# A change to a kernel

A Trainium2 kernel in raw Bass. Each change is traced through the code before it is run; then its result is given, and at the end why.

## The inputs

From the reference program:

~~~python
D_MODEL = 1024
BATCH = 1
SEQ = 1024
DEPTH = 2
POOL_WINDOWS = (2, 4, 8, 16)
N_POOL_GROUPS = 4
POOL_GROUP = D_MODEL // N_POOL_GROUPS
HEAD_DIM = 64
N_HEADS = D_MODEL // HEAD_DIM
N_KV_HEADS = 4
GROUP_SIZE = N_HEADS // N_KV_HEADS
N_BRANCH = 3
CMP_LEN = 32
CMP_STRIDE = 16
CMP_HIDDEN = 4 * HEAD_DIM
SLC_LEN = 64
N_SEL = 4
WINDOW = 256
Q_BLOCK = 128
FORCED_SCORE = 1.0e4
N_BUCKETS = 32
MAX_DISTANCE = 128
D_FF = (7 * D_MODEL) // 2
N_EXPERTS = 8
TOP_K = 2
EPS = 1e-6
NEG = -1e30
TINY = 1e-30
kernel_name = "yoco_pool_nsa_moe_hybrid"
_drawn_inputs = setup_inputs
def setup_inputs(seed: int = 0) -> dict:
    key = jax.random.key(seed)
    ks = iter(jax.random.split(key, 32))
    f32 = jnp.float32
    def nrm(shape, fan_in):
        return jax.random.normal(next(ks), shape, f32) * (fan_in ** -0.5)
    def gain(shape):
        return 1.0 + 0.05 * jax.random.normal(next(ks), shape, f32)
    n_a = DEPTH // 2
    n_b = DEPTH - n_a
    n_dense = (DEPTH + 1) // 2
    n_moe = DEPTH // 2
    HD = N_HEADS * HEAD_DIM
    return {
        "x": jax.random.normal(next(ks), (BATCH, SEQ, D_MODEL), f32),
        "rel_bias": 0.5 * jax.random.normal(next(ks), (N_BUCKETS, N_HEADS), f32),
        "norm_mix": gain((DEPTH, D_MODEL)),
        "norm_ffn": gain((DEPTH, D_MODEL)),
        "pool_w": nrm((n_a, N_POOL_GROUPS, POOL_GROUP, POOL_GROUP), POOL_GROUP),
        "pool_scale": gain((n_a, D_MODEL)),
        "norm_kv": gain((D_MODEL,)),
        "w_kv": nrm((D_MODEL, 2 * N_BRANCH * N_KV_HEADS * HEAD_DIM), D_MODEL),
        "g_k": gain((N_BRANCH, HEAD_DIM)),
        "cmp_pos": 0.1 * jax.random.normal(next(ks), (2, CMP_LEN, HEAD_DIM), f32),
        "cmp_w1": nrm((2, CMP_LEN * HEAD_DIM, CMP_HIDDEN), CMP_LEN * HEAD_DIM),
        "cmp_w2": nrm((2, CMP_HIDDEN, HEAD_DIM), CMP_HIDDEN),
        "w_qg": nrm((n_b, D_MODEL, HD + N_BRANCH * N_HEADS), D_MODEL),
        "g_q": gain((n_b, HEAD_DIM)),
        "w_o": nrm((n_b, HD, D_MODEL), HD),
        "ffn_wg": nrm((n_dense, D_MODEL, D_FF), D_MODEL),
        "ffn_wu": nrm((n_dense, D_MODEL, D_FF), D_MODEL),
        "ffn_wd": nrm((n_dense, D_FF, D_MODEL), D_FF),
        "router": nrm((n_moe, D_MODEL, N_EXPERTS), D_MODEL),
        "moe_wg": nrm((n_moe, N_EXPERTS, D_MODEL, D_FF), D_MODEL),
        "moe_wu": nrm((n_moe, N_EXPERTS, D_MODEL, D_FF), D_MODEL),
        "moe_wd": nrm((n_moe, N_EXPERTS, D_FF, D_MODEL), D_FF),
    }
def setup_inputs(seed=0):
    import zlib
    import numpy as np
    out = dict(_drawn_inputs(seed))
    spreads = {}
    factors = {'norm_kv': 2.702, 'g_k': 4.384, 'g_q': 4.023}
    for name, (base, spread) in spreads.items():
        noise = np.random.default_rng([zlib.crc32(name.encode()), seed]).standard_normal(out[name].shape)
        drawn = base * np.exp(spread * noise) if base else spread * noise
        out[name] = __import__('jax').numpy.asarray(drawn.astype(out[name].dtype))
    for name, factor in factors.items():
        out[name] = (out[name] * factor).astype(out[name].dtype)
    return out
~~~

## The kernel

This version passes the check below. Parts that the changes do not touch are left out, as marked.

~~~python
import concourse.bass as bass
from concourse import mybir
from contextlib import ExitStack, contextmanager
F32, F32R, I32, U32 = mybir.dt.float32, mybir.dt.float32r, mybir.dt.int32, mybir.dt.uint32
ALU, ACT, AX = mybir.AluOpType, mybir.ActivationFunctionType, mybir.AxisListType
SEQ, TILES, EPS = 1024, 8, 1e-6
N_GRP, GRP = 4, 256
N_EXP = 8
N_HEADS, N_KV, DH = 16, 4, 64
N_BUCKETS = 32
# ... lines 11 to 18 stand in the diff
    ROUTE_AT[_name] = (ROUTE_CONSTS, _len)
    ROUTE_CONSTS += _len
@contextmanager
def phase_semaphores(nc):
    taken = []
    def new(name):
        taken.append(nc.alloc_semaphore(name))
# ... lines 26 to 29 left out
P = 128
D = 1024
KT = D // P
FF = 3584
MT = FF // P
GROUP = 2
NG = MT // GROUP
# ... lines 37 to 43 stand in the diff
        def sb(n, shape, dt=F32):
            return ctx.enter_context(nc.sbuf_tensor(f"{name}_{n}", shape, dt))
        def sem(n):
            return new_semaphore(f"{name}_{n}")
        stage, gu_raw = sb("stage", [P, CAP, D]), [sb(f"gu_raw{r}", [P, 2 * D]) for r in range(4)]
        s_gu_loaded = [sem(f"gu_loaded{r}") for r in range(4)]
# ... lines 50 to 52 left out
        ids = sb("ids", [P, CAP], mybir.dt.uint32)
        gu_hi = [sb(f"gu_hi{s}", [P, 2, KT, P], F32R) for s in range(2)]
        gu_lo = [sb(f"gu_lo{s}", [P, 2, KT, P], F32R) for s in range(2)]
        wd_raw = [sb(f"wd_raw{s}", [P, GROUP, D]) for s in range(2)]
        wd_hi = [sb(f"wd_hi{s}", [P, GROUP, D], F32R) for s in range(2)]
        wd_lo = [sb(f"wd_lo{s}", [P, GROUP, D], F32R) for s in range(2)]
        act_gate = [sb(f"act_gate{s}", [P, CAP * P]) for s in range(2)]
        hid = [sb(f"hid{s}", [P, CAP * P]) for s in range(2)]
        hid_hi = [sb(f"hid_hi{s}", [P, GROUP, CAP * P], F32R) for s in range(2)]
        hid_lo = [sb(f"hid_lo{s}", [P, GROUP, CAP * P], F32R) for s in range(2)]
        ht_hi = sb("ht_hi", [P, KT, CAP * P], F32R)
        ht_lo = sb("ht_lo", [P, KT, CAP * P], F32R)
        yacc = sb("yacc", [P, CAP, D])
# ... lines 66 to 71 left out
        s_silu, s_hid, s_hhi, s_hlo = sem("silu_done"), sem("hid_done"), sem("hid_hi_done"), sem("hid_lo_done")
        s_yready, s_yadded = sem("y_ready"), sem("y_added")
        s_ring_done = sem("ring_done")
        s_zeroed, s_stored, s_store_seen = sem("yacc_zeroed"), sem("y_stored"), sem("store_seen")
        s_ids, s_rows, s_hid_zeroed = sem("ids_loaded"), sem("rows_loaded"), sem("hid_zeroed")
        s_hid_tr, s_row_weights, s_last_seen = sem("hid_turned"), sem("row_weights"), sem("last_seen")
        s_tr, s_tr_hi, s_tr_lo = sem("tr_done"), sem("tr_hi_done"), sem("tr_lo_done")
        block = ctx.enter_context(nc.Block())
        def job_count(eng):
            return eng.value_load(n_jobs, min_val=2, max_val=MAX_JOBS)
        def field(eng, j, f, lo, hi):
            return eng.value_load(jobs[0:1, bass.ds(j * E_REC + f, 1)], min_val=lo, max_val=hi)
        def each_job(eng, body):
# ... lines 85 to 100 stand in the diff
                with eng.If(count == 0):
                    eng.nop()
                with eng.Else():
                    end = eng.value_load(jobs[0:1, WIDTH_ENDS_AT + c:WIDTH_ENDS_AT + c + 1], min_val=0, max_val=MAX_JOBS)
                    first = 0
                    if c + 1 < len(widths):
                        first = eng.value_load(jobs[0:1, WIDTH_ENDS_AT + c + 1:WIDTH_ENDS_AT + c + 2], min_val=0, max_val=MAX_JOBS)
                    with eng.Fori(first, end) as j:
                        body(j, widths[c])
                eng.nop()
        @block.sync
        def _(sp):
            def source(j):
                return field(sp, j, 0, 0, wd.shape[0] // FF - 1)
            def load_gate_up(ws, j, n, r, first=False):
# ... lines 116 to 118 left out
                sp.dma_start(gu_raw[r][:, :], wgu[bass.ds((ws * MT + tile) * P, P), :]).then_inc(s_gu_loaded[r], 16)
# ... lines 120 to 125 left out
            sp.wait_ge(s_rows, 16 * CAP)
# ... lines 127 to 145 left out
            for r in range(2, RING):
                sp.wait_ge(s_gu_loaded[r], gu_load_count(ended, r, r))
                sp.sem_inc(s_ring_done, 1)
        @block.gpsimd
        def _(pool):
            def clear():
                for b in range(2):
                    pool.memset(hid_hi[b][:, :, :].bitcast(F32), 0.0).then_inc(s_hid_zeroed, 1)
                    pool.memset(hid_lo[b][:, :, :].bitcast(F32), 0.0).then_inc(s_hid_zeroed, 1)
            def fetch(j):
# ... lines 156 to 161 stand in the diff
                pool.wait_ge(s_tr, j * KT + KT)
                fetch(j + 1)
                base = field(pool, j, 1, 0, last_base)
                def tile_done(t, tiles):
                    unit = 12 // tiles
                    pool.wait_ge(s_yadded, j * 24 * NG + (24 * NG + unit * (2 * t + 2)))
                    pool.sem_inc(s_store_seen, 1)
                put(pool, j, base, yacc, s_stored, per_height, tile_done)
                pool.wait_ge(s_stored, j * (16 * stores) + 16 * stores)
                pool.sem_inc(s_store_seen, 1)
            each_job(pool, store_job)
        @block.scalar
        def _(act):
            def tr_hi(j1):
                for k in range(KT):
                    act.wait_ge(s_tr, j1 * KT + (k + 1))
                    act.copy(ht_hi[:, k, :], ps[k % 4][:, 0:CAP * P]).then_inc(s_tr_hi, 1)
# ... lines 179 to 186 left out
            def one_job(j, W):
                def job(W):
# ... lines 189 to 195 left out
                    def hidhi(N, Q, s, b):
                        act.wait_ge(s_yready, Q * 24 + 24)
                        if W == P:
                            act.wait_ge(s_hid_tr, N + 1)
                            act.copy(hid_hi[b][:, s, 0:W], up_ps[s][:, 0:W]).then_inc(s_hhi, 1)
                        else:
                            act.wait_ge(s_hid, N + 3)
                            act.copy(hid_hi[b][:, s, 0:W], hid[s][:, 0:W]).then_inc(s_hhi, 1)
                    def wdhi(q, b):
                        Q = j * NG + q
                        act.wait_ge(s_wd_loaded[b], j * (8 * NG) + (q - b) * 8 + 16)
                        act.wait_ge(s_yready, Q * 24 + 24)
                        act.copy(wd_hi[b][:, :, :], wd_raw[b][:, :, :]).then_inc(s_wd_hi, 1)
# ... lines 209 to 237 left out
        def _(dve):
            dve.sem_inc(s_hid, 2)
            dve.sem_inc(s_yadded, 24)
            dve.sem_inc(s_gu_lo, 2)
            dve.sem_inc(s_wd_lo, 2)
            dve.sem_inc(s_hlo, 2)
            def tr_lo(j1):
                for k in range(KT):
                    dve.wait_ge(s_tr_hi, j1 * KT + (k + 1))
                    dve.tensor_tensor(ht_lo[:, k, :], ps[k % 4][:, 0:CAP * P], ht_hi[:, k, :], ALU.subtract).then_inc(s_tr_lo, 1)
            def split(j, n, s, r):
                dve.wait_ge(s_gu_hi, j * MT + n + 1)
                dve.tensor_tensor(gu_lo[s][:, :, :, :].rearrange("p a k c -> p (a k c)"), gu_raw[r][:, :],
                                  gu_hi[s][:, :, :, :].rearrange("p a k c -> p (a k c)"), ALU.subtract).then_inc(s_gu_lo, 1)
            split(0, 0, 0, 0)
            tr_lo(0)
            split(0, 1, 1, 1)
# ... lines 255 to 261 stand in the diff
                        dve.wait_ge(s_gu, N + 3)
                        dve.tensor_tensor(hid[s][:, 0:W], act_gate[s][:, 0:W],
# ... lines 264 to 269 stand in the diff
                        dve.wait_ge(s_wd_hi, j * NG + q + 1)
                        dve.tensor_tensor(wd_lo[b][:, :, :], wd_raw[b][:, :, :], wd_hi[b][:, :, :], ALU.subtract).then_inc(s_wd_lo, 1)
                    def add_y(q):
                        dve.wait_ge(s_zeroed, j + 1)
                        for u in range(2 * tiles):
                            t, h = u // 2, u % 2
                            dve.wait_ge(s_yready, (j * NG + q) * 24 + (48 + unit * (u + 1)))
                            dve.wait_ge(s_yadded, (j * NG + q) * 24 + unit * (u + 1))
                            part = yacc[:, t, h * 512:(h + 1) * 512]
                            dve.scalar_tensor_tensor(out=part, in0=y_ps[u % 4][:, :], scalar=row_weights[1][:, t:t + 1], in1=part,
                                                     op0=ALU.mult, op1=ALU.add).then_inc(s_yadded, unit)
                    def post_and_split(m, s, b, r, first=False):
                        product(j * MT + m, s)
                        if W == P and not first:
                            hidlo(j * MT + (m - 1), 1 - s, b if s else 1 - b)
                        split(j, m + 2, s, r % RING)
                        if W > P:
                            hidlo(j * MT + m, s, b)
# ... lines 288 to 294 stand in the diff
                    post_and_split(1, 1, 0, 3)
                    with dve.Fori(0, NG // 2 - 1) as it:
                        m = it * 4
                        post_and_split(m + 2, 0, 1, 0)
                        wdlo(it * 2 + 1, 1)
                        add_y(it * 2)
# ... lines 301 to 316 left out
        def _(pe):
            pe.sem_inc(s_gu, 2)
            pe.sem_inc(s_yready, 48)
            def transpose_rows(j1):
                pe.wait_ge(s_rows, j1 * 16 * CAP + 16 * CAP)
                for k in range(KT):
                    if k >= 4:
                        pe.wait_ge(s_tr_lo, j1 * KT + (k - 3))
                    for t in range(CAP):
                        last = pe.transpose(ps[k % 4][:, t * P:(t + 1) * P], stage[:, t, k * P:(k + 1) * P], ident)
                    last.then_inc(s_tr, 1)
# ... lines 328 to 334 stand in the diff
                        pe.wait_ge(s_hid, N + 1)
                        if W == P:
                            pe.wait_ge(s_gu_hi, N + 1)
                            rows_by_weights(n, s)
                            return
                        pe.wait_ge(s_gu_lo, N + 3)
                        for half, (out, done) in enumerate(((gate_ps[s], s_gate), (up_ps[s], s_gu))):
# ... lines 342 to 347 left out
                    def rows_by_weights(n, s):
# ... lines 349 to 355 left out
                        for half, done in enumerate((s_gate, s_gu)):
                            pe.matmul(both[:, half, :], ht_hi[:, KT - 1, 0:P], gu_lo[s][:, half, KT - 1, :],
                                      start=False, stop=(half == 1)).then_inc(done, 1)
                    def turn_hidden(n, s):
                        N = j * MT + n
                        pe.wait_ge(s_hid, N + 3)
                        pe.wait_ge(s_hlo, N + 1)
                        pe.transpose(up_ps[s][:, 0:P], hid[s][:, 0:P], ident).then_inc(s_hid_tr, 1)
# ... lines 364 to 367 left out
                    def down(q, b):
                        Q = j * NG + q
                        pe.wait_ge(s_hlo, Q * 2 + 4)
                        pe.wait_ge(s_wd_lo, Q + 3)
                        for u in range(2 * tiles):
# ... lines 373 to 381 stand in the diff
                                                 start=False, stop=(a == GROUP - 1))
                            last.then_inc(s_yready, unit)
                    pe.wait_ge(s_tr_lo, j * KT + KT)
                    for n in range(4):
                        tile(n, n % 2, first=(n == 0))
# ... lines 387 to 395 left out
                    if W == P:
                        turn_hidden(MT - 1, 1)
                        pe.wait_ge(s_hlo, j * MT + MT + 2)
                    else:
                        pe.sem_inc(s_hid_tr, MT)
# ... lines 401 to 405 left out
class Chain:
    def __init__(self, eng, sem, base):
        self.eng, self.sem, self.base, self.n = eng, sem, base, 0
    def step(self, instruction):
        self.n += 1
        instruction.then_inc(self.sem, 1)
        self.eng.wait_ge(self.sem, self.base + self.n)
# ... lines 413 to 427 left out
def pool_mixer(nc, x, gain_mix, gain_ffn, pool_scale, pool_w, bands, x_mid, h_rows, h_parts, identity, ident,
               k_gains, k_gain_dram, rel_bias, onehot, vec_dram, ffn_wgu, gu_raw, s_gu_loaded):
    NB1, NK = N_BUCKETS + 1, (2 * N_KV + 1) * DH
    with ExitStack() as ctx:
        new_semaphore = ctx.enter_context(phase_semaphores(nc))
        def sb(n, shape, dt=F32):
            return ctx.enter_context(nc.sbuf_tensor(f"pool_{n}", shape, dt))
# ... lines 435 to 452 left out
        s_small, s_gains, s_table, s_neg, s_product, s_vec_mm, s_vec_made, s_stored = (
# ... lines 454 to 461 left out
        def rows(dram, i):
            return dram[i * P:(i + 1) * P, :]
        @block.sync
        def _(sp):
            sp.dma_start(xt[0][:, :], rows(x, 0)).then_inc(s_x[0], 16)
            sp.dma_start(g_mix[:, :], broadcast_rows(gain_mix, D)).then_inc(s_g_mix, 16)
            sp.dma_start(band[:, :, :, :], bands).then_inc(s_band, 16)
            sp.dma_start(xt[1][:, :], rows(x, 1)).then_inc(s_x[1], 16)
            sp.dma_start(w[:, :, :, :], pool_w.rearrange("g (k p) d -> p g k d", p=P)).then_inc(s_w, 16)
            sp.dma_start(xt[2][:, :], rows(x, 2)).then_inc(s_x[2], 16)
            sp.dma_start(g_scale[:, :], broadcast_rows(pool_scale, D)).then_inc(s_g_scale, 16)
            sp.dma_start(g_ffn[:, :], broadcast_rows(gain_ffn, D)).then_inc(s_g_ffn, 16)
            for i in range(3, TILES):
                sp.dma_start(xt[i][:, :], rows(x, i)).then_inc(s_x[i], 16)
# ... lines 476 to 479 left out
            sp.dma_start(ident, identity).then_inc(s_small, 16)
            for i in range(TILES):
                sp.wait_ge(s_mid, i + 1)
                sp.dma_start(rows(x_mid, i), mid[i % 3][:, :]).then_inc(s_mid_out[i % 3], 16)
# ... lines 484 to 486 left out
            sp.dma_start(k_gain_dram, gk[:, :]).then_inc(s_stored, 16)
            sp.wait_ge(s_vec_made, len(spans))
            sp.dma_start(vec_dram, vec[:, :]).then_inc(s_stored, 16)
            sp.wait_ge(s_small, 16)
            sp.wait_ge(s_stored, 32)
# ... lines 492 to 494 left out
        def _(pool):
            pool.memset(minus_half[:, :], -0.5).then_inc(s_half, 1)
            pool.wait_ge(s_half, 1)
            def rstd(n, rs, ss, i, sums_made, done):
                pool.wait_ge(sums_made, i + 1)
                pool.sem_inc(s_seen, 1)
# ... lines 501 to 540 left out
        def _(dve):
# ... lines 542 to 553 left out
            def row_parts(i):
# ... lines 555 to 558 left out
                dve.tensor_tensor(t1, late_first, first, ALU.subtract).then_inc(s_parts, 1)
                dve.tensor_tensor(t3, late_second, late_first, ALU.subtract).then_inc(s_parts, 1)
                dve.wait_ge(s_parts, 4 * i + 1)
                dve.tensor_tensor(t2, late_second, t1, ALU.subtract).then_inc(s_parts, 1)
                dve.wait_ge(s_parts, 4 * i + 3)
                dve.tensor_tensor(t4, second, t2, ALU.subtract).then_inc(s_parts, 1)
# ... lines 565 to 621 left out
def dense_ffn(nc, h_rows, h_parts, gu_raw, s_gu_loaded, wgu, wd, hid_parts, wd_parts, x_mid, x1, ident, next_loads, x_parts, row_sums, row_scales,
              normed, s_x1_out):
    W = 512
# ... lines 625 to 631 left out
    with ExitStack() as ctx:
        new_semaphore = ctx.enter_context(phase_semaphores(nc))
        def sb(stack, n, shape, dt=F32):
            return stack.enter_context(nc.sbuf_tensor(f"ffn_{n}", shape, dt))
# ... lines 636 to 657 left out
        hid = quarter[0].rearrange("p a (h n) -> p a h n", n=W)
# ... lines 659 to 678 left out
        def weights(n, p):
            if p in SUM_NO:
                return w_sum[p][:, :]
            at = {1: 0, 2: 1, 4: 3}[p]
            return gu_raw[n % 2][:, at * W:(at + 1) * W]
        def row_part(p, i):
            if p in h_parts:
                return h_parts[p][:, i, :]
            tile, at = {1: (0, 0), 2: (0, W), 3: (4, W)}[p]
# ... lines 688 to 696 left out
        def pair_stored(eng, q):
            eng.wait_ge(s_hid_out[q % 2], 48 * (q // 2 + 1))
# ... lines 699 to 701 left out
        def _(sp):
            def load_gate_up(n):
# ... lines 704 to 706 left out
                sp.dma_start(gu_raw[n % 2], wgu[n * P:(n + 1) * P, :]).then_inc(s_gu_loaded[n % 2], 16)
            def load_down(q):
# ... lines 709 to 712 left out
                sp.dma_start(wd_raw, wd[2 * q * P:(2 * q + 2) * P, :].rearrange("(a p) (h n) -> p a h n", p=P, n=W)).then_inc(s_wd_loaded, 16)
# ... lines 714 to 716 left out
            def store_hidden(q):
                sp.wait_ge(s_hid_1, 2 * q + 2)
                sp.wait_ge(s_hid_2, 2 * q + 2)
                sp.dma_start(hid_rows[q // 2, q % 2][:, 0, :], hid[:, 0, 0, :]).then_inc(s_hid_out[q % 2], 16)
                sp.dma_start(hid_rows[q // 2, q % 2][:, 1:3, :], hid[:, 1, :, :]).then_inc(s_hid_out[q % 2], 16)
# ... lines 722 to 871 left out
        def _(dve):
            def rows_lo(kind):
                for u, p, i in units()[4 * kind:4 * kind + 4]:
                    dve.wait_ge(s_h_hi, u + 1)
                    part = (slice(None), slice(None), slice(i * P, (i + 1) * P))
                    dve.tensor_tensor(h_lo[p][part], turn_bank(u), h_hi[p][part], ALU.subtract).then_inc(s_h_lo, 1)
            def last_row_parts(which):
                first, second, late_first, late_second = (h_rows[:, t, at:at + W] for t in (3, 7) for at in (0, W))
                t1, t2, t3, t4 = (h_parts[p][:, 3, :] for p in (5, 6, 7, 4))
                for p in which:
# ... lines 882 to 884 left out
                    dve.tensor_tensor(to, of, less, ALU.subtract).then_inc(s_last_part[p], 1)
            def weights_lo(n, p):
                dve.wait_ge(s_whi[p], n + 1)
                dve.tensor_tensor(w_lo[p][:, :, :].rearrange("p k n -> p (k n)"), weights(n, p),
                                  w_hi[p][:, :, :].rearrange("p k n -> p (k n)"), ALU.subtract).then_inc(s_wlo[p], 1)
# ... lines 890 to 1055 left out
        def _(pe):
# ... lines 1057 to 1080 left out
            def down(x):
# ... lines 1082 to 1090 left out
                for t, a in [(t, a) for t in range(4) for a in range(2)] if last_chunk else [(t, a) for a in range(2) for t in range(4)]:
                    out, rows = down_banks(n)[t][:, :], slice(t * P, (t + 1) * P)
# ... lines 1093 to 1110 left out
def project_heads(nc, h_rows, xt_lo, w_kvq, w_gate, k_gain, ident, qkv, kt_dram, qt_dram, gates, raw, w_lo1,
# ... lines 1112 to 1116 left out
    with ExitStack() as ctx:
        new_semaphore = ctx.enter_context(phase_semaphores(nc))
        def sb(n, shape, dt=F32):
            return ctx.enter_context(nc.sbuf_tensor(f"kvq_{n}", shape, dt))
# ... lines 1121 to 1145 left out
        s_hsq, s_hsum, s_hrs, s_scaled, s_norm, s_hhi, s_hlo, s_htr, s_tout_made = (
# ... lines 1147 to 1152 left out
        def rows(dram, i):
# ... lines 1154 to 1167 left out
        def _(sp):
# ... lines 1169 to 1180 left out
            side = 0
# ... lines 1182 to 1236 left out
        def _(act):
# ... lines 1238 to 1258 left out
            def square_heads(n):
# ... lines 1260 to 1263 left out
                cols = head_count(n) * DH
# ... lines 1265 to 1418 left out
        def _(pe):
# ... lines 1420 to 1451 left out
            def multiply_gates(half):
                tiles = slice(4 * half, 4 * half + 4)
# ... lines 1454 to 1486 left out
def compress_keys(nc, zrow, first_w1, pos, w1, w2, kc_gain, ident, kct, vc, gates, load_q):
    NBL = 64
    with ExitStack() as ctx:
        new_semaphore = ctx.enter_context(phase_semaphores(nc))
        def sb(n, shape, dt=F32):
            return ctx.enter_context(nc.sbuf_tensor(f"cmp_{n}", shape, dt))
# ... lines 1493 to 1655 left out
def attend(nc, qkv, kt_dram, qt, load_q, s_q, ot, s_ot_out, kt, kct, vc, gates, win, cmpb, sel_const, row_valid, ident, ot_dram, first_sum, shared,
           p_slc, first_out_weights):
    with ExitStack() as ctx:
        new_semaphore = ctx.enter_context(phase_semaphores(nc))
        def sb(n, shape, dt=F32):
            return ctx.enter_context(nc.sbuf_tensor(f"att_{n}", shape, dt))
        def sem(n):
            return new_semaphore(f"att_{n}")
        R = N_HEADS // N_KV
        NBL, NSB = 64, 16
# ... lines 1666 to 1783 left out
        def _(act):
            def copy_pt(m):
# ... lines 1786 to 1788 left out
                rows = NBL if m in first_pt else P
# ... lines 1790 to 1834 left out
        def _(dve):
# ... lines 1836 to 1838 left out
            def scale_of(k):
# ... lines 1840 to 1844 left out
                at, c = (4 * g + b // 2) * 3 + 1, slice(k % 8, k % 8 + 2)
                chain.step(dve.reciprocal(sums[:, c], sums[:, c]))
                dve.tensor_tensor(scale[:, c], gates[:, i, at:at + 2], sums[:, c], ALU.mult).then_inc(s_scale, 1)
# ... lines 1848 to 1863 left out
            def cmp_less(i):
                pc = p_cmp[i % 2]
                dve.tensor_tensor(pc[:, :, :], pc[:, :, :], bc(c_min[:, :], NBL), ALU.subtract).then_inc(s_cready, 1)
# ... lines 1867 to 1896 left out
            def select_blocks(i):
# ... lines 1898 to 1901 left out
                dve.tensor_scalar(sel[i % 2][:, :, :], pick[:, :, :], 1.0, NEG, ALU.subtract, ALU.mult).then_inc(s_sel, 1)
# ... lines 1903 to 1935 left out
            for i in range(TILES):
                for g in range(N_KV):
                    u = 4 * i + g
                    for b in range(8):
# ... lines 1940 to 1949 left out
                        if i + 1 < TILES:
                            at = 8 * g + b
# ... lines 1952 to 1972 left out
        def _(pe):
# ... lines 1974 to 2019 left out
            def values(m):
# ... lines 2021 to 2028 left out
                rows = NBL if branch == "cmp" else P
# ... lines 2030 to 2044 left out
            for kind, x, y in order:
# ... lines 2046 to 2053 left out
                waiting = (x - 1, y) if kind == "unit" and x else None
# ... lines 2055 to 2059 left out
def project_out(nc, ot_rows, w_o, x1, gain, router_gain, router, ident, x2_rows, h_rows, consts, before, token_ids, jobs, slot_ids, slot_to,
# ... lines 2061 to 2063 left out
    NR, NW = MAX_JOBS + 1, len(JOB_WIDTHS)
    with ExitStack() as ctx:
        new_semaphore = ctx.enter_context(phase_semaphores(nc))
        def sb(n, shape, dt=F32):
            return ctx.enter_context(nc.sbuf_tensor(f"out_{n}", shape, dt))
# ... lines 2069 to 2085 left out
        top, hit, low, rest = sb("top", [P, 2, TILES]), sb("hit", [P, N_EXP]), sb("low", [P, 1]), sb("rest", [P, N_EXP])
# ... lines 2087 to 2093 left out
        left, above = sb("left", [P, N_EXP, LONGEST]), sb("above", [P, NW, E3])
        level, height, code, key, order = (sb(n, [P, E3]) for n in ("level", "height", "code", "key", "order"))
        square, at = sb("square", [P, E3, E3]), sb("at", [P, NR, E3])
# ... lines 2097 to 2112 left out
        def rows(dram, i):
# ... lines 2114 to 2118 left out
        def _(sp):
# ... lines 2120 to 2126 left out
            def load_x(i):
                if i >= 2:
                    sp.wait_ge(s_x2, 2 * (i - 1))
                sp.dma_start(xt[i % 2][:, :], rows(x1, i)).then_inc(s_x[i % 2], 16)
# ... lines 2131 to 2146 left out
            for i in range(TILES):
                sp.wait_ge(s_x2, 2 * (i + 1))
                sp.dma_start(rows(x2_rows, i), x2[i % 3][:, :]).then_inc(s_x2_out[i % 3], 16)
# ... lines 2150 to 2153 left out
                sp.dma_start(rows(h_rows, i), ht[i % 2][:, :]).then_inc(s_h_out[i % 2], 16)
# ... lines 2155 to 2159 left out
        def _(pool):
            pool.memset(minus_half[:, :], -0.5).then_inc(s_half, 1)
            pool.memset(ones[:, :], 1.0).then_inc(s_one, 1)
            pool.memset(jobs[:, :], 0).then_inc(s_spare, 1)
            pool.memset(slot_ids[:, SLOT_TILES:SLOT_TILES + LONGEST], 0).then_inc(s_spare, 1)
            pool.memset(slot_to[:, SLOT_TILES:SLOT_TILES + LONGEST], SEQ).then_inc(s_spare, 1)
            pool.memset(slot_weights[:, SLOT_TILES:SLOT_TILES + LONGEST], 0.0).then_inc(s_spare, 1)
# ... lines 2167 to 2181 left out
            for i in range(TILES):
                pool.wait_ge(s_sq, i + 1)
                pool.sem_inc(s_seen, 1)
# ... lines 2185 to 2229 left out
        def _(dve):
            chain = Chain(dve, s_chain, 0)
            def weights_lo(n):
# ... lines 2233 to 2235 left out
                dve.tensor_tensor(w_lo[part], w_raw[n][:, :, :], w_hi[part], ALU.subtract).then_inc(s_wlo, 1)
            def rows_lo(i):
                dve.wait_ge(s_othi, i + 1)
                dve.tensor_tensor(ot_lo[i % 2][:, :, :], ot[i % 2][:, :, :], ot_hi[i % 2][:, :, :], ALU.subtract).then_inc(s_otlo, 1)
            def do(out, a, b, op):
                chain.step(dve.tensor_tensor(out, a, b, op))
# ... lines 2242 to 2256 left out
            def choose(i):
                logits = l_ps
                dve.wait_ge(s_l, i + 1)
                def best(values, choice):
                    reduce(top[:, choice, i:i + 1], values, ALU.max)
                    chain.step(dve.scalar_tensor_tensor(out=hit[:, :], in0=values, scalar=top[:, choice, i:i + 1], in1=const("down"),
                                                        op0=ALU.is_equal, op1=ALU.mult))
                    reduce(low[:, :], hit[:, :], ALU.max)
                    chain.step(dve.tensor_scalar(chosen[:, i, choice, :], hit[:, :], low[:, 0:1], None, ALU.is_equal))
                best(logits, 0)
                chain.step(dve.scalar_tensor_tensor(out=rest[:, :], in0=chosen[:, i, 0, :], scalar=LOWEST, in1=logits,
                                                    op0=ALU.mult, op1=ALU.add))
                best(rest[:, :], 1)
                dve.tensor_tensor(both[:, i, :], chosen[:, i, 0, :], chosen[:, i, 1, :], ALU.add).then_inc(s_both, 1)
                dve.wait_ge(s_both, i + 1)
                dve.tensor_tensor(ahead[:, i + 1, :], ahead[:, i, :].bitcast(F32), both[:, i, :].bitcast(F32), ALU.add).then_inc(s_ahead, 1)
                dve.tensor_tensor(apart[:, i:i + 1], top[:, 1, i:i + 1], top[:, 0, i:i + 1], ALU.subtract).then_inc(s_apart, 1)
                dve.wait_ge(s_ahead, i + 1)
            def place_rows(i):
                dve.wait_ge(s_pos, i + 1)
                dve.tensor_tensor(place[:, :], pos_ps, const("base"), ALU.add).then_inc(s_taken, 1)
# ... lines 2278 to 2289 left out
                dve.tensor_tensor(gate_lo[:, i, :], weights[:, i, :], gate_hi[:, i, :].bitcast(F32), ALU.subtract).then_inc(s_slot, 1)
# ... lines 2291 to 2310 left out
            for i in range(TILES):
# ... lines 2312 to 2314 left out
                if i:
                    choose(i - 1)
# ... lines 2317 to 2322 left out
            choose(TILES - 1)
            place_rows(TILES - 1)
            dve.wait_ge(s_total, 1)
            flat = left[:, :, :].rearrange("p e c -> p (e c)")
            do(left[:, :, :], last(total_ps, LONGEST), const("skip").rearrange("p (e c) -> p e c", c=LONGEST), ALU.subtract)
            do(above[:, :, :], mid(flat, NW), const("limit").rearrange("p (n e) -> p n e", e=E3), ALU.is_gt)
            reduce(level[:, :], above[:, :, :].rearrange("p n e -> p e n"))
            chain.step(dve.scalar_tensor_tensor(out=key[:, :], in0=level[:, :], scalar=float(E3), in1=const("index"),
# ... lines 2331 to 2338 stand in the diff
            reduce(record[:, :], at[:, :, :])
            chain.step(dve.tensor_copy(record_i[0:1, :], record[0:1, :]))
            dve.wait_ge(s_spare, 4)
            fields = jobs[0:1, 0:E_REC * NR].rearrange("p (r f) -> p r f", f=E_REC)
            def decoded(f):
# ... lines 2344 to 2350 left out
            reduce(ends[:, 0:NW], above[:, :, :])
            chain.step(dve.tensor_copy(ends[:, NW:2 * NW], ends[:, 0:NW]))
            do(ends[:, NW:2 * NW - 1], ends[:, 0:NW - 1], ends[:, 1:NW], ALU.subtract)
            chain.step(dve.tensor_copy(jobs[0:1, WIDTH_ENDS_AT:WIDTH_ENDS_AT + 2 * NW], ends[0:1, :]))
            dve.wait_ge(s_ids, TILES)
            ids_one = id_ps[:, 0, :]
            chain.step(dve.tensor_scalar(slot_ids[:, 0:SLOT_TILES], ids_one, -1.0, 0.0, ALU.add, ALU.max))
            chain.step(dve.tensor_scalar(free[:, :], ids_one, 0.0, 2.0 * SEQ, ALU.is_equal, ALU.mult))
            chain.step(dve.scalar_tensor_tensor(out=slot_to[:, 0:SLOT_TILES], in0=ids_one, scalar=-1.0, in1=free[:, :],
# ... lines 2360 to 2434 left out
def trunk(nc, x, onehot, rel_bias, gain_mix0, gain_ffn0, gain_ffn1, pool_w, pool_scale, chunk_gains, w_kvq, w_gate, k_gains,
          cmp_pos, cmp_w1, cmp_w2, w_o, ffn_wgu, ffn_wd, router_gain, router, moe_wgu, moe_wd, bands, identity, win_mask,
          sel_const, row_valid, route_const, before, token_ids, out):
    def dram(name, shape, dt=F32):
        return nc.dram_tensor(name, shape, dt, kind="Internal").ap()
# ... lines 2440 to 2447 left out
    with ExitStack() as whole:
        def sb(stack, name, shape, dt=F32):
            return stack.enter_context(nc.sbuf_tensor(name, shape, dt))
        ident_t = sb(whole, "ident", [P, P])
        ident = ident_t[:, :]
        k_gain_dram = dram("k_gain_dram", [1, (2 * N_KV + 1) * DH])
        ot, s_ot_out = [sb(whole, f"att_ot{s}", [P, 2, P]) for s in range(2)], [nc.alloc_semaphore(f"ot_out{s}") for s in range(2)]
        first_sum, shared = sb(whole, "first_sum", [P, 2 * D]), sb(whole, "shared", [P, 2 * D])
        s_gu_first = [nc.alloc_semaphore(f"gu_first{s}") for s in range(2)]
        s_raw_first, s_gain, s_wo_first = (nc.alloc_semaphore(n) for n in ("raw_first", "chunk_gain", "wo_first"))
        s_x1_out = [nc.alloc_semaphore(f"x1_out{n}") for n in range(4)]
# ... lines 2459 to 2479 left out
        with ExitStack() as att:
# ... lines 2481 to 2488 left out
            s_q = [nc.alloc_semaphore(f"queries{s}") for s in range(2)]
# ... lines 2490 to 2492 left out
            with ExitStack() as early:
# ... lines 2494 to 2496 left out
                def compress_inputs(sp, done):
                    for z in range(2):
                        rows = qkv[:, z * 256:(z + 1) * 256].rearrange("(m p l) (g d) -> p m g l d", p=P, l=2, d=DH)
                        for m in range(SEQ // 2 // P):
                            for l in range(2):
                                sp.dma_start(zrow[z][:, m, :, l, :], rows[:, m, :, l, :]).then_inc(done, 16)
# ... lines 2503 to 2506 left out
                project_heads(nc, h_rows[:, :, :], xt_lo, w_kvq, w_gate, k_gain_dram[:, 0:2 * N_KV * DH], ident, qkv, kt_dram, qt_dram, gates, raw, w_lo1,
                              lambda sp, m, parts, done: bias_tables(sp, m, parts, bias_vec, win, win_mask, cmpb, done),
                              compress_inputs, first_sum, gains, row_sums, row_scales, normed, s_raw_first, s_gain, s_x1_out)
                compress_keys(nc, zrow, first_w1, cmp_pos, cmp_w1, cmp_w2, k_gain_dram[:, 2 * N_KV * DH:(2 * N_KV + 1) * DH],
                              ident, kct, vc, gates, load_q)
            kt = sb(att, "kt", [P, 2 * N_KV, 2, SEQ], F32R)
            attend(nc, qkv, kt_dram, qt, load_q, s_q, ot, s_ot_out, kt, kct, vc, gates, win, cmpb, sel_const, row_valid, ident, ot_dram, first_sum, shared,
                   p_slc, first_out_weights)
        jobs = sb(whole, "jobs", [1, RECORD_WORDS], I32)
# ... lines 2516 to 2521 stand in the diff
            pool.tensor_copy(ids[:, :], slot_ids[:, bass.ds(base, LONGEST)]).then_inc(s_ids, 1)
            pool.wait_ge(s_ids, j + 1)
            pool.sem_inc(s_ids_seen, 1)
            for t in range(LONGEST):
                pool.indirect_dma_start(out=stage[:, t, :], out_offset=None, in_=h_moe,
                                        in_offset=bass.IndirectOffsetOnAxis(ap=ids[:, t:t + 1], axis=0)).then_inc(s_rows, 16)
# ... lines 2528 to 2548 stand in the diff
def rel_bucket(dist):
    import math
    import numpy as np
    n = np.maximum(dist, 0)
    exact = N_BUCKETS // 2
# ... lines 2554 to 2556 left out
def shape_constants():
# ... lines 2558 to 2560 left out
    def put(first, dist):
        last = N_BUCKETS - 1
        for c, (d, b) in enumerate(zip(dist, rel_bucket(dist))):
# ... lines 2564 to 2567 left out
    put(0, 255 - np.arange(3 * P - 1))
# ... lines 2569 to 2641 left out
~~~

## The check

Each version is built for the chip and then run in the instruction-level simulator with its race detector on. The run must end, and the outputs must be finite and agree with the reference within bounds. A version can fail by a data race, a semaphore race, a deadlock, NaN or inf, wrong values, a read of memory that it has not written, or a refusal by the build. The simulator fills memory that was never written with NaN and refuses most reads of bytes that still belong to an earlier tile. The race detector takes semaphore waits and drains, with what follows from them, as order. Queue order serves between TensorE's matmuls and transposes, except in the row-tile case below; on another engine it does not order a compute instruction's write after an earlier compute instruction's read, whatever the distance. It also counts as data races, when nothing orders them, two engines on one PSUM bank and 32-partition quadrant, reads included; two matmuls from different row tiles of one tiling mode into one bank and quadrant; and two Pool instructions in which different Q7 cores both read or both write the same 16 partitions, the cores being counted from each operand's start partition. A wait on an engine's compute instruction covers its earlier compute instructions. Most reads of SBUF or PSUM bytes last written under another tensor's name are refused, padding included.

## Change 1, to the kernel above

~~~diff
--- before.py
+++ after.py
@@ -11,8 +11,9 @@
 NEG, LOWEST = -1e30, -3.0e38
 NEAR, CB = 384, 120
 VEC = NEAR + 16 * 128
-MAX_JOBS, JOB_COUNT_AT, WIDTH_ENDS_AT, WIDTH_COUNTS_AT = 13, 56, 56, 62
-JOB_WIDTHS, LONGEST, RECORD_WORDS = (128, 224, 256, 320, 352, 384), 3, 68
+MAX_JOBS, JOB_COUNT_AT, WIDTH_ENDS_AT, WIDTH_COUNTS_AT = 13, 56, 56, 63
+JOB_WIDTHS, LONGEST, RECORD_WORDS = (128, 192, 224, 256, 320, 352, 384), 3, 70
+JOB_SHAPES = ((1, 0), (1, 1), (2, 0), (2, 1), (3, 0))
 ROUTE_AT, ROUTE_CONSTS = {}, 0
 for _name, _len in (("down", N_EXP), ("base", N_EXP), ("record", MAX_JOBS + 1), ("index", LONGEST * N_EXP), ("skip", LONGEST * N_EXP),
                     ("limit", len(JOB_WIDTHS) * LONGEST * N_EXP), ("code", LONGEST * N_EXP), ("place", 128)):
@@ -37,7 +38,10 @@
 SLOT_TILES = N_EXP * TILES
 E_REC = 4
 SEGMENTS = 7
-def swiglu_jobs(nc, name, wgu, wd, jobs, n_jobs, gather, put, stores, last_base, ident, widths, row_weights):
+def job_shape(width):
+    rest = width % P
+    return (width // P, 1) if 0 < rest <= P // 2 else (-(-width // P), 0)
+def swiglu_jobs(nc, name, wgu, wd, jobs, n_jobs, gather, put, stores, last_base, ident, widths, row_weights, double, s_doubled):
     CAP = -(-max(widths) // P)
     with ExitStack() as ctx:
         new_semaphore = ctx.enter_context(phase_semaphores(nc))
@@ -85,16 +89,17 @@
             with eng.Fori(0, job_count(eng)) as j:
                 body(j)
         def per_height(eng, j, body):
-            height = field(eng, j, 2, 1, CAP)
-            with eng.If(height == 2):
-                body(2)
-            with eng.Else():
-                with eng.If(height == 3):
-                    body(3)
+            shape = field(eng, j, 2, 1, len(JOB_SHAPES))
+            def choose(n):
+                if n == 1:
+                    body(JOB_SHAPES[0])
+                    return
+                with eng.If(shape == n):
+                    body(JOB_SHAPES[n - 1])
                 with eng.Else():
-                    body(1)
+                    choose(n - 1)
                 eng.nop()
-            eng.nop()
+            choose(len(JOB_SHAPES))
         def each_width(eng, body):
             for c in reversed(range(len(widths))):
                 count = eng.value_load(jobs[0:1, WIDTH_COUNTS_AT + c:WIDTH_COUNTS_AT + c + 1], min_val=0, max_val=MAX_JOBS)
@@ -156,6 +161,7 @@
                 base = field(pool, j, 1, 0, last_base)
                 gather(pool, j, base, stage, ids, s_ids, s_rows)
             fetch(0)
+            double(pool)
             clear()
             def store_job(j):
                 pool.memset(yacc[:, :, :], 0.0).then_inc(s_zeroed, 1)
@@ -255,7 +261,8 @@
             dve.wait_ge(s_hid_zeroed, 4)
             def one_job(j, W):
                 def job(W):
-                    tiles = -(-W // P)
+                    whole, half_tile = job_shape(W)
+                    tiles = whole + half_tile
                     unit = 12 // tiles
                     def product(N, s):
                         dve.wait_ge(s_silu, N + 1)
@@ -264,6 +271,12 @@
                                           gate_ps[s][:, W:2 * W] if W == P else up_ps[s][:, 0:W], ALU.mult).then_inc(s_hid, 1)
                     def hidlo(N, s, b):
                         dve.wait_ge(s_hhi, N + 1)
+                        if half_tile:
+                            at = whole * P
+                            dve.tensor_tensor(hid_lo[b][:, s, 0:at], hid[s][:, 0:at], hid_hi[b][:, s, 0:at], ALU.subtract)
+                            dve.tensor_tensor(hid_hi[b][:, s, at + P // 2:W + P // 2], hid[s][:, at:W], hid_hi[b][:, s, at:W],
+                                              ALU.subtract).then_inc(s_hlo, 1)
+                            return
                         dve.tensor_tensor(hid_lo[b][:, s, 0:W], up_ps[s][:, 0:W] if W == P else hid[s][:, 0:W],
                                           hid_hi[b][:, s, 0:W], ALU.subtract).then_inc(s_hlo, 1)
                     def wdlo(q, b):
@@ -288,7 +301,12 @@
                     base = field(dve, j, 1, 0, last_base)
                     dve.wait_ge(s_yadded, j * 24 * NG + 24)
                     dve.sem_inc(s_last_seen, 1)
-                    dve.tensor_copy(row_weights[1][:, :], row_weights[0][:, bass.ds(base, LONGEST)]).then_inc(s_row_weights, 1)
+                    if half_tile:
+                        dve.wait_ge(s_doubled, 32)
+                        dve.tensor_copy(row_weights[1][:, :], row_weights[0][:, bass.ds(base, LONGEST)])
+                        dve.tensor_copy(row_weights[1][:, whole:whole + 1], row_weights[2][:, bass.ds(base + whole, 1)]).then_inc(s_row_weights, 1)
+                    else:
+                        dve.tensor_copy(row_weights[1][:, :], row_weights[0][:, bass.ds(base, LONGEST)]).then_inc(s_row_weights, 1)
                     post_and_split(0, 0, 0, 2, first=True)
                     wdlo(0, 0)
                     dve.wait_ge(s_row_weights, j + 1)
@@ -328,7 +346,8 @@
             transpose_rows(0)
             def one_job(j, W):
                 def job(W):
-                    tiles = -(-W // P)
+                    whole, half_tile = job_shape(W)
+                    tiles = whole + half_tile
                     unit = 12 // tiles
                     def gate_up(n, s):
                         N = j * MT + n
@@ -373,9 +392,16 @@
                             t, h = u // 2, u % 2
                             out = y_ps[u % 4][:, :]
                             pe.wait_ge(s_yadded, Q * 24 + (24 + unit * max(u - 3, 0)))
+                            rows = slice(t * P, (t + 1) * P)
+                            cols = slice(h * 512, (h + 1) * 512)
+                            if t == whole:
+                                high = slice(t * P, t * P + P // 2)
+                                pe.matmul(out, hid_hi[b][:, 0, rows], wd_hi[b][:, 0, cols], start=True, stop=False)
+                                for a in range(GROUP):
+                                    pe.matmul(out[0:P // 2, :], hid_hi[b][:, a, high], wd_lo[b][:, a, cols], start=False, stop=False)
+                                pe.matmul(out, hid_hi[b][:, 1, rows], wd_hi[b][:, 1, cols], start=False, stop=True).then_inc(s_yready, unit)
+                                continue
                             for a in range(GROUP):
-                                rows = slice(t * P, (t + 1) * P)
-                                cols = slice(h * 512, (h + 1) * 512)
                                 pe.matmul(out, hid_hi[b][:, a, rows], wd_hi[b][:, a, cols], start=(a == 0), stop=False)
                                 pe.matmul(out, hid_hi[b][:, a, rows], wd_lo[b][:, a, cols], start=False, stop=False)
                                 last = pe.matmul(out, hid_lo[b][:, a, rows], wd_hi[b][:, a, cols],
@@ -2331,8 +2357,8 @@
                                                 op0=ALU.mult, op1=ALU.subtract))
             do(square[:, :, :], mid(key[:, :], E3), last(key[:, :], E3), ALU.is_gt)
             reduce(order[:, :], square[:, :, :])
-            do(height[:, :], above[:, 0, :], above[:, 1 + JOB_WIDTHS.index(P), :], ALU.add)
-            do(height[:, :], height[:, :], above[:, 1 + JOB_WIDTHS.index(2 * P), :], ALU.add)
+            do(height[:, :], level[:, :], above[:, JOB_WIDTHS.index(256), :], ALU.subtract)
+            do(height[:, :], height[:, :], above[:, JOB_WIDTHS.index(384), :], ALU.subtract)
             do(code[:, :], height[:, :], const("code"), ALU.add)
             do(at[:, :, :], mid(order[:, :], NR), last(const("record"), E3), ALU.is_equal)
             do(at[:, :, :], at[:, :, :], mid(code[:, :], NR), ALU.mult)
@@ -2516,6 +2542,8 @@
         slot_ids, slot_to = (sb(whole, n, [P, SLOT_TILES + LONGEST], U32) for n in ("slot_ids", "slot_to"))
         slot_weights = sb(whole, "slot_weights", [P, SLOT_TILES + LONGEST])
         job_to, job_weights = sb(whole, "job_to", [P, LONGEST], U32), sb(whole, "job_weights", [P, LONGEST])
+        twice_weights = sb(whole, "twice_weights", [P, SLOT_TILES + LONGEST])
+        s_doubled = nc.alloc_semaphore("moe_doubled")
         project_out(nc, ot_dram, w_o, x1, gain_ffn1, router_gain, router, ident, out, h_moe, route_const, before, token_ids, jobs,
                     slot_ids, slot_to, slot_weights, shared, s_wo_first, s_ot_out)
         def expert_rows(pool, j, base, stage, ids, s_ids, s_rows):
@@ -2528,21 +2556,36 @@
         s_ids_seen = nc.alloc_semaphore("ids_seen")
         s_taken, s_put_seen = (nc.alloc_semaphore(f"moe_{n}") for n in ("taken", "put_seen"))
         spare = dram("spare", [LONGEST, LONGEST])
+        low, high = slice(0, P // 2), slice(P // 2, P)
+        def double(pool):
+            for side in (low, high):
+                pool.dma_start(twice_weights[side, :], slot_weights[low, :]).then_inc(s_doubled, 16)
         def add_to_output(pool, j, base, yacc, s_stored, per_height, tile_done):
             pool.tensor_copy(job_to[:, :], slot_to[:, bass.ds(base, LONGEST)]).then_inc(s_taken, 1)
             pool.wait_ge(s_taken, j + 1)
             pool.sem_inc(s_put_seen, 1)
-            def add_tiles(tiles):
-                for t in range(tiles):
+            def add_tiles(shape):
+                whole, half_tile = shape
+                tiles = whole + half_tile
+                for t in range(whole):
                     tile_done(t, tiles)
                     pool.indirect_dma_start(out=out, out_offset=bass.IndirectOffsetOnAxis(ap=job_to[:, t:t + 1], axis=0),
                                             in_=yacc[:, t, :], in_offset=None, bounds_check=SEQ - 1, oob_is_err=False,
                                             compute_op=ALU.add).then_inc(s_stored, 16)
-                for t in range(tiles, LONGEST):
+                if half_tile:
+                    tile_done(whole, tiles)
+                    for n, side in enumerate((low, high)):
+                        if n:
+                            pool.wait_ge(s_stored, j * (16 * (LONGEST + 1)) + 16 * (whole + 1))
+                        pool.indirect_dma_start(out=out, out_offset=bass.IndirectOffsetOnAxis(ap=job_to[low, whole:whole + 1], axis=0),
+                                                in_=yacc[side, whole, :], in_offset=None, bounds_check=SEQ - 1, oob_is_err=False,
+                                                compute_op=ALU.add).then_inc(s_stored, 16)
+                for t in range(tiles + half_tile - 1, LONGEST):
                     pool.dma_start(spare[t:t + 1, :], ident_t[0:1, 0:LONGEST]).then_inc(s_stored, 16)
             per_height(pool, j, add_tiles)
-        swiglu_jobs(nc, "moe", moe_wgu, moe_wd, jobs, jobs[0:1, JOB_COUNT_AT:JOB_COUNT_AT + 1], expert_rows, add_to_output, LONGEST,
-                    SLOT_TILES - 2, ident, JOB_WIDTHS, row_weights=(slot_weights, job_weights))
+        swiglu_jobs(nc, "moe", moe_wgu, moe_wd, jobs, jobs[0:1, JOB_COUNT_AT:JOB_COUNT_AT + 1], expert_rows, add_to_output, LONGEST + 1,
+                    SLOT_TILES - 2, ident, JOB_WIDTHS, row_weights=(slot_weights, job_weights, twice_weights),
+                    double=double, s_doubled=s_doubled)
 _INS = ["x", "onehot", "rel_bias", "gain_mix0", "gain_ffn0", "gain_ffn1", "pool_w", "pool_scale", "chunk_gains", "w_kvq", "w_gate",
         "k_gains", "cmp_pos", "cmp_w1", "cmp_w2", "w_o", "ffn_wgu", "ffn_wd", "router_gain", "router", "moe_wgu", "moe_wd", "bands",
         "identity", "win_mask", "sel_const", "row_valid", "route_const", "before", "token_ids"]
~~~

### Trace

1. The diff, in order.
- Constants: a width 192 is added; `WIDTH_COUNTS_AT` becomes 63, `RECORD_WORDS` 70, and `JOB_SHAPES` is new.
- `job_shape` and the parameters `double`, `s_doubled` are new.
- `per_height`: dispatch on record field 2 over five shapes.
- Pool: `double(pool)` runs after `fetch(0)`.
- DVE `job`: `whole`, `half_tile`, `tiles`. `hidlo` writes the low part of the half tile into `hid_hi[b]`. There are two copies into `row_weights[1]`.
- PE `job` and `down`: a separate half-tile path in `y_ps[u % 4]`.
- `project_out`: `height` is formed from `level`.
- `trunk`: `twice_weights`, `s_doubled`, DMAs in `double`, shapes in `add_to_output`, and `stores` = `LONGEST + 1`.

2. Record layout. `E_REC * NR` is 4*14 = 56, so fields fill words 0..55. Ends take 56..62 and counts 63..69, 70 words in all. The store `jobs[0:1, WIDTH_ENDS_AT:WIDTH_ENDS_AT + 2 * NW]` is 56..69. This closes.

3. Shapes. Remainder 64 gives a half tile for 192, (1,1), and 320, (2,1). Remainder 96 gives (2,0) for 224 and (3,0) for 352. 128, 256 and 384 give (1,0), (2,0), (3,0). All are in `JOB_SHAPES`.

4. Height. The old formula shows `above[0]` as left > 0 and `above[1+k]` as left > width k. `level` is therefore 1..7 for the seven widths. Subtracting `above[3]` (left > 224) and `above[6]` (left > 352) gives 1,2,3,3,4,5,5, as `JOB_SHAPES` wants. Each `do` goes through `chain.step`, which waits. Whether the packed code has room for 5 depends on the lines of `decoded` and the "code" constant, which are left out.

5. `per_height` recursion. n = 5, 4, 3, 2 are tested and n = 1 is the else. Each `If` has its `Else`, and `eng.nop()` follows. Units are 12//1, 12//2 and 12//3, all exact, so a group still adds 24 to `s_yready` and `s_yadded`.

6. `double`. Two Pool DMAs copy `slot_weights[low, :]` into both halves of `twice_weights`, each incrementing `s_doubled` by 16. The only wait is for the full 32, so sharing the semaphore hides no partial completion. All 128 partitions of 67 columns are written under that name before DVE reads them. The index `base + whole` reaches at most 62 + 2 = 64, inside 67.

7. `hidlo` at W = 192: `at` = 128. The first subtraction writes `hid_lo` 0:128. The second reads `hid` and `hid_hi` 128:192 and writes `hid_hi` 192:256. At W = 320 it reads 256:320 and writes 320:384. Neither overlaps its own input.
Can the write hit `hid_hi[b]` while PE still reads it from two groups ago? `hidlo` waits `s_hhi` N+1. The ACT copy behind it waited `s_yready` at Q*24+24, which with the initial 48 means group Q-2 has finished. The order is transitive. The first subtraction has no increment, but the second one's `s_hlo` covers it. PE waits `s_hlo` at Q*2+4 before reading. This closes.

8. Stale columns. Widths run from widest to narrowest. At 224 after 320, columns 224:256 hold old finite values, and the initial memset covers the case with no earlier job. At 192 the half tile reads 128:256, all written by ACT and DVE. No unwritten read arises.

9. PE half tile. For `t == whole`, the first matmul starts all 128 output partitions. Two matmuls with `hid_hi[..., high]` (64 columns) add `wd_lo` onto partitions 0:64, and the last adds the second `wd_hi` product over 128 and stops. The Trainium skill's PSUM page says a matmul without `first_mm` adds where the bit is set. The first matmul set the bits in all quadrants, so partitions 0:64 hold hi*hi + hi*lo and 64:128 hold lo*hi. All contract over K = 128, so no different row tiles meet. The arithmetic is right once the two halves are added.

10. Stores. With a half tile: `whole` + 2 stores plus range(whole+1, 3), which is 4. Without: `whole` plus range(whole-1, 3), also 4. This agrees with `16 * stores` = 64 per job. The second half's accumulate waits for `j * 64 + 16 * (whole + 1)`, exactly every earlier store of the job including the first half. So two read-modify-writes of the same rows never overlap. `tile_done(whole, tiles)` waits for the tile's last `s_yadded`. Index rows `job_to[low]` pair with 64 rows of `yacc`, on either side. The printed lines do not show whether the builder minds an index tile at partition 0 with data at 64.

11. The row weights. In the half-tile branch:
`dve.wait_ge(s_doubled, 32)`
`dve.tensor_copy(row_weights[1][:, :], row_weights[0][:, bass.ds(base, LONGEST)])`
`dve.tensor_copy(row_weights[1][:, whole:whole + 1], row_weights[2][:, bass.ds(base + whole, 1)]).then_inc(s_row_weights, 1)`
Does anything order the second write after the first? At W = 192, `whole` = 1. The first writes columns 0, 1, 2 on all partitions, and the second writes column 1 on all partitions. The bytes of column 1, 4 per partition, are written by both. The first carries no increment, and no wait or drain stands between them. `s_row_weights` is awaited only after both. At W = 320 the same happens on column 2.

12. Is queue order enough? Both are Vector instructions. The check takes waits and drains as order, and queue order is granted between TensorE's matmuls and transposes, except in the row-tile case, and not between these two Vector instructions. The Trainium skill's Vector engine page warns that the DRAIN between operations is not a data-visibility fence; it measures read-after-write there and gives no guarantee for two overlapping writes. The reads of the previous job are covered by `dve.wait_ge(s_yadded, j * 24 * NG + 24)`, but that wait stands before both copies and orders nothing between them.
The sums in `add_y` and the chained steps in `project_out` each place a wait before rewriting the same bytes. The pair here is two adjacent writes with none.

13. Is the branch reached? It runs for any job of width 192 or 320, that is, a left-over count in 129..192 or 257..320. Eight experts share 2048 assignments, 256 on average, so counts above 256 and up to 320 are to be expected. Every such job makes the pair.

14. Weighing. The counts, shapes, bank use and accumulate order close. The overlapping, unordered writes of `row_weights[1][:, whole]` are there in every half-tile job on every schedule. The values would likely be right in queue order, so a report on order comes before any wrong number. The room in the left-out decode and the legality of the mixed-partition index are possible but unshown faults. The forecast is a data race on `job_weights` between the two DVE copies.

Verdict before the run: it fails with a data race (chance of passing: 24 in 100).

### Result

The version failed with a data race.

~~~text
RaceCondition: Single-core race (core 0)
WRITE(job_weights) without proper synchronization with prior op WRITE(job_weights) which is DVE instruction #2983, but this WRITE is only synchronized with DVE instructions through #2982.
Prior Instruction I-24609 : DVE TensorCopy out=[dt.float32@job_weights_set:[[3, 128], [1, 3]]] in=[dt.float32@slot_weights_set:R[DVE_tmp_24612][[67, 128], [1, 3]]] 
Current Instruction I-24614 : DVE TensorCopy out=[dt.float32@job_weights_set+2:[[3, 128], [1, 1]]] in=[dt.float32@twice_weights_set:R[DVE_tmp_24619][[67, 128], [1, 1]]]  update:S[moe_row_weights]++1
~~~

## Trying a fix

Step 11 found this fault. Instruction #2983 is the LONGEST-wide copy into `job_weights`. The current write, I-24614 at offset +2 with `moe_row_weights`, is column `whole` = 2, so W = 320. Disjoint columns remove the overlap without a wait; `hidlo` and `double` write disjoint ranges already.

~~~diff
--- before.py
+++ after.py
@@ -304,5 +304,5 @@
                     if half_tile:
                         dve.wait_ge(s_doubled, 32)
-                        dve.tensor_copy(row_weights[1][:, :], row_weights[0][:, bass.ds(base, LONGEST)])
+                        dve.tensor_copy(row_weights[1][:, 0:whole], row_weights[0][:, bass.ds(base, whole)])
                         dve.tensor_copy(row_weights[1][:, whole:whole + 1], row_weights[2][:, bass.ds(base + whole, 1)]).then_inc(s_row_weights, 1)
                     else:
~~~

The copies now write columns 0:`whole` and `whole` alone, sharing no byte. `add_y` reads only columns below `tiles` = `whole` + 1, all of them written, and `s_row_weights` on the second copy covers the first. No count or space changes. What remains is what the race may have hidden: the packed code with height 5, the 64-partition matmuls inside a 128-partition group, and the half-tile accumulates with indices from partition 0. These weigh moderately against a pass. Chance of passing: 73 in 100.

The patched version passed the check.

The pass confirms that the overlap was the fault; the half-tile matmuls and the paired accumulates, which a 320-wide job uses, also pass, though not on a chip. No printed line shows that the run made a job of height 5, and the decode of the height is left out. The patch cures it: no column is written twice and no wait is added. It gives up nothing of the change; a half-tile job merely leaves the unused columns past `whole` unrefreshed. The printed lines show no other place to mend.

## Why change 1 failed

The deciding rule is the check's: on an engine other than TensorE, a write that overlaps an earlier one needs a wait or a drain between them, and queue order does not supply it. Before the change a single copy filled the tile for each job, and `dve.wait_ge(s_yadded, j * 24 * NG + 24)` preceded it.

Whether a chip would be harmed is unclear. The Trainium skill's PSUM page calls the Vector queue strict FIFO, and its Vector engine page measures stale reads after writes; neither is a measurement of two overlapping writes.

The trace in hindsight. Steps 11 and 12 decided it and hold. The failing run bears out step 13: it reached a 320-wide job, where the trace argued from an average of 256. Steps 4 and 10 left open the left-out decode of the height code and the index tile at partition 0 with data at 64; the patched version keeps both, and the check accepts them for the jobs that its run made. Step 14's view that the values would be right in queue order was not tested on the failing version.

To carry over. When an added Vector instruction, such as a copy that overrides one column, writes into a tile that an earlier Vector instruction also writes, check that the two outputs are disjoint or that a wait or a drain, or what follows from one, orders the second after the first.
